# A change to a kernel

A Trainium2 kernel in Tile. Each change is traced through the code before it is run; then its result is given, and at the end why.

## The inputs

From the reference program:

~~~python
D_MODEL = 1024
BATCH = 1
SEQ = 1024
DEPTH = 2
D_MIX = D_MODEL
DN_HEADS = 4
DN_HEAD_DIM = 128
DN_WIDTH = DN_HEADS * DN_HEAD_DIM
DN_CONV = 4
CHUNK = 64
SC_WIDTH = D_MIX - DN_WIDTH
SC_GROUPS = 4
SC_GROUP_DIM = SC_WIDTH // SC_GROUPS
SC_CONV = 3
D_FF = ((8 * D_MODEL + 3 * 256 - 1) // (3 * 256)) * 256
W_IN_COLS = 4 * DN_WIDTH + 2 * DN_HEADS + 3 * SC_WIDTH
EPS = 1e-6
kernel_name = 'hybrid_gdn_shortconv_swiglu'
_drawn_inputs = setup_inputs
def setup_inputs(seed: int = 0) -> dict:
    key = jax.random.key(seed)
    ks = jax.random.split(key, 16)
    f32 = jnp.float32
    def nrm(k, shape, scale):
        return jax.random.normal(k, shape, f32) * scale
    def gain(k, shape):
        return 1.0 + 0.02 * jax.random.normal(k, shape, f32)
    x = nrm(ks[0], (BATCH, SEQ, D_MODEL), 1.0)
    norm1_g = gain(ks[1], (DEPTH, D_MODEL))
    w_in = nrm(ks[2], (DEPTH, D_MODEL, W_IN_COLS), D_MODEL ** -0.5)
    dn_conv_w = nrm(ks[3], (DEPTH, DN_CONV, 3 * DN_WIDTH), DN_CONV ** -0.5)
    dn_a_log = jnp.log(jax.random.uniform(ks[4], (DEPTH, DN_HEADS), f32, 1.0, 16.0))
    dt = jnp.exp(jax.random.uniform(ks[5], (DEPTH, DN_HEADS), f32, math.log(1e-3), math.log(1e-1)))
    dn_dt_bias = dt + jnp.log(-jnp.expm1(-dt))
    dn_norm_g = gain(ks[6], (DEPTH, DN_HEAD_DIM))
    sc_conv_w = nrm(ks[7], (DEPTH, SC_CONV, SC_WIDTH), SC_CONV ** -0.5)
    sc_norm_g = gain(ks[8], (DEPTH, SC_WIDTH))
    w_out = nrm(ks[9], (DEPTH, D_MIX, D_MODEL), D_MIX ** -0.5)
    norm2_g = gain(ks[10], (DEPTH, D_MODEL))
    ffn_w_gate = nrm(ks[11], (DEPTH, D_MODEL, D_FF), D_MODEL ** -0.5)
    ffn_w_up = nrm(ks[12], (DEPTH, D_MODEL, D_FF), D_MODEL ** -0.5)
    ffn_w_down = nrm(ks[13], (DEPTH, D_FF, D_MODEL), D_FF ** -0.5)
    final_norm_g = gain(ks[14], (D_MODEL,))
    return {'x': x, 'norm1_g': norm1_g, 'w_in': w_in, 'dn_conv_w': dn_conv_w,
            'dn_a_log': dn_a_log, 'dn_dt_bias': dn_dt_bias, 'dn_norm_g': dn_norm_g,
            'sc_conv_w': sc_conv_w, 'sc_norm_g': sc_norm_g, 'w_out': w_out,
            'norm2_g': norm2_g, 'ffn_w_gate': ffn_w_gate, 'ffn_w_up': ffn_w_up,
            'ffn_w_down': ffn_w_down, 'final_norm_g': final_norm_g}
def setup_inputs(seed=0):
    import zlib
    import numpy as np
    out = dict(_drawn_inputs(seed))
    spreads = {}
    factors = {'dn_norm_g': 5.197, 'sc_norm_g': 3.296, 'norm2_g': 3.07, 'final_norm_g': 2.871}
    for name, (base, spread) in spreads.items():
        noise = np.random.default_rng([zlib.crc32(name.encode()), seed]).standard_normal(out[name].shape)
        drawn = base * np.exp(spread * noise) if base else spread * noise
        out[name] = __import__('jax').numpy.asarray(drawn.astype(out[name].dtype))
    for name, factor in factors.items():
        out[name] = (out[name] * factor).astype(out[name].dtype)
    return out
~~~

## The kernel

This version passes the check below. Parts that the changes do not touch are left out, as marked.

~~~python
from contextlib import ExitStack
import concourse.bass as bass
import concourse.tile as tile
from concourse import mybir
from concourse.masks import make_identity
from concourse._compat import with_exitstack
F32 = mybir.dt.float32
F32R = mybir.dt.float32r
I32 = mybir.dt.int32
AF = mybir.ActivationFunctionType
ALU = mybir.AluOpType
AX = mybir.AxisListType
PSUM = bass.MemoryType.PSUM
DRAM = bass.MemoryType.DRAM
P = 128
T = 1024
D = 1024
KD = D // P
HALF = 512
NH = 4
NC = T // P
DFF = 2816
NF = DFF // P
EPS = 1e-6
BASE = 32
LAG, TOK_LAG, SC_LAG, INV_LAG, GATE_LAG = 6, 36, 30, 110, 10
NHB = 32
QORD = ("P1", "P6", "P5", "P2", "P7", "P3", "P4")
ADDS = {"P1": (0,), "P6": (), "P5": (1, 3), "P2": (0,), "P7": (2, 3), "P3": (1,), "P4": (2,)}
BANKS = ("ch0", "ch1", "o0", "o1", "mm", "mm", "aux", "fx")
BT = {"P1": [("h", "h")] * 4, "P2": [("h", "h")] * 4, "P6": [("h", "h")] * 4, "P5": [("h", "h")] * 4,
      "P7": [("k", "q")] * 4, "P3": [("kdec", "v2")] * 4, "P4": [("U", "Y"), ("U", "Y"), ("row", "A"), ("row", "A")]}
BT2 = {"P1": [("h", "h")] * 3, "P5": [("h", "h")] * 3, "P2": [("h", "h")] * 3, "P6": [("h", "h")] * 3,
       "P7": [("k", "q")] * 3, "P3": [("kdec", "v2")] * 3, "P4": [("k", "q"), ("kdec", "v2"), ("h", "h")]}
STG = ("pre", "h", "pre", "h", "pre", "h")
GJ = 3
NG = 3
def dram_ap(t, offset, dims):
    a = t[:]
    return bass.AP(a.tensor, a.offset + offset, dims)
@with_exitstack
def tile_hybrid(ctx, tc, x, norm1_g, w_in, dn_conv_w, dn_a_log, dn_dt_bias, dn_norm_g,
# ... lines 43 to 45 left out
    V, S, G, PE = nc.vector, nc.scalar, nc.gpsimd, nc.tensor
    dma = nc.sync.dma_start
    DEPTH = norm1_g.shape[0]
    const = ctx.enter_context(tc.tile_pool(name="const", bufs=1))
    ring = ctx.enter_context(tc.tile_pool(name="ring", bufs=4))
    hpool = ctx.enter_context(tc.tile_pool(name="hpool", bufs=NHB))
    wp = ctx.enter_context(tc.tile_pool(name="wp", bufs=1))
    prep_ = ctx.enter_context(tc.tile_pool(name="prep", bufs=3))
    sm = ctx.enter_context(tc.tile_pool(name="sm", bufs=2))
    pp = ctx.enter_context(tc.tile_pool(name="pp", bufs=1, space=PSUM))
    SB = {"y": 2, "z": 4, "k": 4, "q": 4, "row": 2, "eta": 1, "sqp": 1, "kdec": 4, "v2": 4, "U": 4, "A": 4,
          "Y": 4, "ub": 1, "yb": 1, "tb": 1, "X": 1, "R": 2, "rr0": 1, "rr1": 1, "vn0": 1, "vn1": 1, "St": 6}
    PS = {"mm": 2, "fx": 1, "aux": 1, "ch0": 1, "ch1": 1, "o0": 1, "o1": 1}
    def sb(tag, name, shape=(P, HALF), dt=F32):
        if tag == "h":
            return hpool.tile([P, HALF], dt, tag=tag, name=name)
        if tag == "pre":
            t = prep_.tile([P, 16 + HALF], dt, tag=tag, name=name)
            return t[0:shape[0], 0:shape[-1]] if len(shape) == 2 else t[:, 0:HALF].rearrange("p (c i) -> p c i", i=shape[-1])
        return wp.tile(list(shape), dt, tag=tag, bufs=SB[tag], name=name)
    def ps_(tag, name, shape=(P, HALF)):
        return pp.tile(list(shape), F32, tag=tag, bufs=PS[tag], name=name)
    dram = ctx.enter_context(tc.tile_pool(name="dram", bufs=1, space=DRAM))
    ident = const.tile([P, P], F32, name="ident")
    make_identity(nc, ident)
    ones1 = const.tile([P, 1], F32, name="ones1")
    G.memset(ones1, 1.0)
    tri = const.tile([P, P], F32, name="tri")
    G.memset(tri, 1.0)
    G.affine_select(out=tri, in_=tri, compare_op=ALU.is_ge, fill=0.0, base=0,
                    pattern=[[1, P]], channel_multiplier=-1)
    n_st1 = DEPTH * (8 + 8 + 48)
    n_st2 = DEPTH * (1 + 12 + 4) + KD
    cst1 = const.tile([P, n_st1], F32, name="cst1")
    cst2 = const.tile([P, n_st2], F32, name="cst2")
    alog = const.tile([P, DEPTH, NH], F32, name="alog")
    dtb = const.tile([P, DEPTH, NH], F32, name="dtb")
    def c_norm1(l, k):
        return cst1[:, l * 8 + k:l * 8 + k + 1]
    def c_norm2(l, k):
        o = DEPTH * 8 + l * 8 + k
        return cst1[:, o:o + 1]
    def c_conv(l, j, c):
        o = DEPTH * 16 + l * 48 + j * 12 + c
        return cst1[:, o:o + 1]
    def c_og(l, k):
        o = l if k < 4 else DEPTH * 13 + l * 4 + (k - 4)
        return cst2[:, o:o + 1]
    def c_sconv(l, j, g):
        o = DEPTH + l * 12 + j * 4 + g
        return cst2[:, o:o + 1]
    xd = dram.tile([P, KD, T], F32, name="xd")
    od = [[dram.tile([P, HALF], F32, name=f"od{k}_{h}") for h in range(2)] for k in range(KD)]
    gd = dram.tile([32, P], F32, name="gd")
    USZ = 129 * 128
    ud = [dram.tile([4 * 129, 128], F32, name=f"ud{i}") for i in range(NH)]
    yd = [dram.tile([4 * 129, 128], F32, name=f"yd{i}") for i in range(NH)]
    wd = [dram.tile([4 * 129, 128], F32, name=f"wd{i}") for i in range(NH)]
    rd = dram.tile([32, P], F32, name="rd")
    hsd = [{q: dram.tile([P, HALF], F32, name=f"hs{p}_{q}") for q in (QORD if p < NG * GJ else QORD[:1] + QORD[3:4] + QORD[5:])}
           for p in range(NF // 2)]
    NB = P // BASE
    def full_ap(t):
        return dram_ap(t, 0, [[128, 128], [USZ, 4], [1, 128]])
    def diag_ap(t):
        return dram_ap(t, 0, [[USZ // NB, 4 * NB], [128, BASE], [1, BASE]])
    def rsqrt(xin, shape, name, stream):
        y = sm.tile(shape, F32, tag=f"rs_y_{stream}", bufs=2, name=f"y_{name}")
        t = sm.tile(shape, F32, tag=f"rs_t_{stream}", bufs=1, name=f"t_{name}")
        h = sm.tile(shape, F32, tag=f"rs_h_{stream}", bufs=1, name=f"h_{name}")
# ... lines 116 to 125 left out
        V.scalar_tensor_tensor(y, t, 1.5 * c, y, ALU.add, ALU.mult)
        return y
    def split_w(view, name, kd=KD, w=P, eng=None, tags=None):
        raw = ring.tile([P, kd, w], F32, tag="raw", bufs=3, name=f"raw_{name}")
        dma(raw, view)
        return split_raw(raw, name, eng, tags)
    def split_raw(raw, name, eng=None, tags=None):
        if tags:
            hi, lo = [sb(t, f"{p}_{name}", list(raw.shape), F32R) for t, p in zip(tags, ("hi", "lo"))]
        else:
            hi = ring.tile(list(raw.shape), F32R, tag="whi", bufs=3, name=f"hi_{name}")
            lo = ring.tile(list(raw.shape), F32R, tag="wlo", bufs=3, name=f"lo_{name}")
        S.copy(hi, raw)
        (eng or V).tensor_tensor(lo, raw, hi.bitcast(F32), ALU.subtract)
        return hi, lo
    last_mm = [None]
    def mm3(ps, w, m, n, tick=None):
        for k in range(n):
            for i, j in ((0, 0), (0, 1), (1, 0)):
                last_mm[0] = PE.matmul(ps, lhsT=w(k)[i], rhs=m(k)[j], start=k + i + j == 0, stop=k + i == n).ins
                if tick:
                    tick()
    def hpair(name, k):
        return [hpool.tile([P, HALF], F32R, tag="h", name=f"h{p}_{name}_{k}") for p in ("hi", "lo")]
    def row_r(ssq, name, stream="n"):
        m = sm.tile([P, 4], F32, tag="rr", bufs=2, name=f"rr_{name}")
        V.tensor_scalar(m, ssq, 1.0 / D, EPS, ALU.mult, ALU.add)
        y = sm.tile([P, 4], F32, tag="rowr", bufs=4, name=f"rowr_{name}")
        V.tensor_copy(y, rsqrt(m, [P, 4], name, stream))
        return y
    def make_h(xs, r, gain, bc, name):
        for c in range(4):
            PE.matmul(bc[:, c * P:(c + 1) * P], lhsT=r[:, c:c + 1].broadcast_to([P, P]), rhs=ident,
                      start=True, stop=True)
        res = []
        for k in range(KD):
            hi, lo = hpair(name, k)
            t = sb("z", f"ht_{name}_{k}")
            V.scalar_tensor_tensor(t, xs(k), gain(k), bc, ALU.mult, ALU.mult)
            S.copy(hi, t)
            (G if k % 2 else V).tensor_tensor(lo, t, hi.bitcast(F32), ALU.subtract)
            res.append((hi, lo))
        return res
    def wsl(w):
        return lambda k: (w[0][:, k, :], w[1][:, k, :])
    XT0 = ["U"] * 4 + ["row", "eta", "row", "sqp"]
    XT1 = ["Y"] * 4 + ["A"] * 4
    pre_w = {}
    def w_in_tile(l, c0, name, w=P):
        key = (l, name)
        if key not in pre_w:
            pre_w[key] = split_w(w_in[l][:, c0:c0 + w].rearrange("(k p) c -> p k c", p=P), name, w=w)
        return pre_w.pop(key)
    def w_in_early(l):
        raw = sm.tile([P, KD, 8], F32, tag="ba_raw", bufs=1, name=f"raw_ba{l}")
        dma(raw, w_in[l][:, 2048:2056].rearrange("(k p) c -> p k c", p=P))
        raws = []
        for c0, name, eng in ((512, f"k{l}_0", G), (0, f"q{l}_0", G), (1024, f"v{l}_0", G)):
            t = ring.tile([P, KD, P], F32, tag="raw", bufs=3, name=f"raw_{name}")
            dma(t, w_in[l][:, c0:c0 + P].rearrange("(k p) c -> p k c", p=P))
            raws.append((t, name, eng))
        def split():
            both = sm.tile([P, KD, 16], F32R, tag="w_ba", bufs=1, name=f"w_ba{l}")
            S.copy(both[:, :, 0:8], raw)
            G.tensor_tensor(both[:, :, 8:16], raw, both[:, :, 0:8].bitcast(F32), ALU.subtract)
            pre_w[l, "ba"] = both
            for t, name, eng in raws:
                pre_w[l, name] = split_raw(t, name, eng)
        return split
    st1 = sb("rr0", "st1", (n_st1, P))
    st2 = sb("rr1", "st2", (n_st2, P))
    xts = []
    for c in range(4):
        xt = sb(("ub", "yb")[c], f"xt_{c}", (P, D)) if c < 2 else \
            ring.tile([P, D], F32, tag=("whi", "wlo")[c - 2], bufs=3, name=f"xt_{c}")
        dma(xt, x[0, c * P:(c + 1) * P, :])
        xts.append(xt)
    split_early = w_in_early(0)
    dma(st1[0:DEPTH * 8, :], norm1_g.rearrange("l (k p) -> (l k) p", p=P))
# ... lines 205 to 217 left out
    XTB = ("ch0", "ch1", "o0", "o1")
    xT = [[sb(XT0[k], f"xT0_{k}") for k in range(KD)], [sb(XT1[k], f"xT1_{k}") for k in range(KD)]]
    ss = sm.tile([P, 4], F32, tag="ss0", name="ss0")
    s2x = sm.tile([P, 4, 2], F32, tag="ss1", bufs=1, name="ss1_0")
    for c, xt in enumerate(xts):
        for kk in range(2):
            sq = sb("v2", f"sq0_{c}_{kk}")
            S.activation(sq, xt[:, kk * HALF:(kk + 1) * HALF], AF.Square, accum_out=s2x[:, c, kk:kk + 1])
        for kk in range(2):
# ... lines 227 to 242 left out
    def x_half1():
        s2x = sm.tile([P, 4, 2], F32, tag="ss1", bufs=1, name="ss1_1")
        for c in range(4):
            for kk in range(2):
                sq = sb("v2", f"sq1_{c}_{kk}")
                S.activation(sq, xp[c][kk], AF.Square, accum_out=s2x[:, c, kk:kk + 1])
                ps = ps_(XTB[(c * 2 + kk) % 4], f"xtp1_{c}_{kk}", (P, 4, P))
# ... lines 250 to 253 left out
        ss = sm.tile([P, 4], F32, tag="ss0", name="ss0_1")
# ... lines 255 to 261 left out
    S.activation(alog, alog, AF.Exp)
    zero = sb("kdec", "zero", (P, 4, P))
    G.memset(zero, 0.0)
    for t in yd + wd:
        dma(full_ap(t), zero)
    for l in range(DEPTH):
        if True:
            w_l = w_in[l]
            hs = [h0, h1]
            sh4 = [P, 4, P]
            def aux(name, shape=(P, HALF)):
                return ps_("aux", name, shape)
            def fx(name, shape=(P, HALF)):
                return ps_("fx", name, shape)
            def bank(tag):
                return lambda name, shape: ps_(tag, name, shape)
            def wcols(c0, n=P):
                return w_l[:, c0:c0 + n].rearrange("(k p) c -> p k c", p=P)
            beta = sm.tile([P, NC, NH], F32, tag="beta", name=f"beta{l}", bufs=1)
            gcum = sm.tile([P, NC, NH], F32, tag="gcum", name=f"gcum{l}", bufs=1)
            neta = sm.tile([P, NC, NH], F32, tag="neta", name=f"neta{l}", bufs=1)
            ngl = sm.tile([P, NC, NH], F32, tag="ngl", name=f"ngl{l}", bufs=1)
            def ba():
# ... lines 285 to 296 left out
                tph = sm.tile([P, NC, 8], F32, tag="ba_tph", bufs=1, name=f"ba_tph{nm}")
                tp = sm.tile([P, NC, 8], F32, tag="ba_tp", bufs=1, name=f"ba_tps{nm}")
# ... lines 299 to 301 left out
                def st(tag):
                    return sm.tile(sh, F32, tag=f"ba_{tag}", bufs=1, name=f"{tag}{nm}")
# ... lines 304 to 328 left out
                grow = sm.tile([32, P], F32, tag="grow", bufs=1, name=f"grow{nm}")
# ... lines 330 to 335 left out
            def spawn(gen, lag=0):
                jobs.append([lag, gen])
            def move(job):
                with tc.issue_after(last_mm[0]):
                    try:
                        job[0] = next(job[1])
                    except StopIteration:
                        jobs.remove(job)
            def tick():
                for job in list(jobs):
                    job[0] -= 1
                    if job[0] <= 0:
                        move(job)
            def drain():
                while jobs:
                    move(min(jobs, key=lambda j: j[0]))
            def proj(w, half, name):
                ps = ps_("mm", f"ps_{name}")
                mm3(ps, wsl(w), lambda k: hs[half][k], KD, tick)
                return ps
            halos = {}
            def halo_of(key):
                if key not in halos:
                    halos[key] = sm.tile([P, 3], F32, tag=f"halo{key}", bufs=1, name=f"halo{key}_{l}")
                return halos[key]
# ... lines 361 to 379 left out
            def kvq(hd, half, ty):
                c0, ch = {"k": (512, 4), "q": (0, 0), "v": (1024, 8)}[ty]
                if (hd, ty) not in kvq_w:
                    kvq_w[hd, ty] = w_in_tile(l, c0 + hd * P, f"{ty}{l}_{hd}")
                nm = f"{ty}{l}_{hd}_{half}"
                ps = proj(kvq_w[hd, ty], half, nm)
                dst = sb({"v": "z"}.get(ty, ty), f"{ty}T_{nm}")
                conv_silu(ps, ch + hd, f"c{ty}{hd}", half, dst, nm)
                units.setdefault((hd, half), {})[ty] = dst
            def sumsq(ps, dst, nm):
                sq = sb("sqp", f"sq{nm}", sh4)
                for c in range(4):
                    S.activation(sq[:, c, :], ps[:, c, :], AF.Square, accum_out=dst[:, c:c + 1])
            def transposed(src, nm, bank):
                t = bank(nm, sh4)
                for c in range(4):
                    PE.transpose(t[:, c, :], src[:, c * P:(c + 1) * P], ident)
                return t
            def s8(tag, nm, bufs=2, n=8):
                return sm.tile([P, n], F32, tag=f"d_{tag}", bufs=bufs, name=f"{tag}_{nm}")
            def key_tok(hd, half):
                nm = f"{l}_{hd}_{half}"
                u, ss = units[hd, half], stat(hd)["ss"]
                ktok = transposed(u["k"], f"ktok_{nm}", aux)
                u["kdec"] = sb("kdec", f"kdec_{nm}", sh4)
                S.copy(u["kdec"], ktok)
                sumsq(ktok, ss[:, half * 4:half * 4 + 4], f"k_{nm}")
            def query_tok(hd, half):
                nm = f"{l}_{hd}_{half}"
                qtok = transposed(units[hd, half]["q"], f"qtok_{nm}", fx)
                sumsq(qtok, stat(hd)["ss"][:, 8 + half * 4:12 + half * 4], f"q_{nm}")
            stats_of = {}
            def stat(hd):
                if hd not in stats_of:
                    nm = f"{l}_{hd}"
                    stats_of[hd] = {"ss": s8("ss", nm, 2, 16), "gl": s8("gl", nm, 3)}
                return stats_of[hd]
# ... lines 417 to 434 left out
                row = sb("row", f"row_{nm}", sh4)
                dma(row, dram_ap(gd, (half * 16 + hd) * P, [[0, P], [NH * P, 4], [1, P]]))
                eta = sb("eta", f"eta_{nm}", sh4)
# ... lines 438 to 447 left out
            def gram(hd, half, slot):
# ... lines 449 to 453 left out
                U = sb("U", f"U_{nm}", sh4)
                A = sb("A", f"A_{nm}", sh4)
# ... lines 456 to 464 left out
                V.tensor_tensor(u["kdec"], u["kdec"], u["kd"].unsqueeze(2).broadcast_to(sh4), ALU.mult)
                u.update(U=U, A=A)
            def value_tok(hd, half):
                nm = f"{l}_{hd}_{half}"
                u = units[hd, half]
                h4 = slice(half * 4, half * 4 + 4)
                vtok = transposed(u["v"], f"vtok_{nm}", aux)
                v2 = sb("v2", f"v2_{nm}", sh4)
                V.scalar_tensor_tensor(v2, vtok, 0.5, u["irk"][:, h4].unsqueeze(2).broadcast_to(sh4),
                                       ALU.mult, ALU.mult)
                u["v2"] = v2
            def invert(g):
                B = BASE
                np_ = 4 * 4 * NB
                ub = sb("ub", f"ub_{l}_{g}", (np_, B, B))
                yb = sb("yb", f"yb_{l}_{g}", (np_, B, B))
                tb = sb("tb", f"tb_{l}_{g}", (np_, B * B // 4))
# ... lines 482 to 497 left out
            def merge(hd, half, slot):
                nm = f"{l}_{hd}_{half}"
                U = units[hd, half]["U"]
                Y = sb("Y", f"Y_{nm}", sh4)
                X = sb("X", f"X_{nm}", (P, 4, 64))
# ... lines 503 to 510 left out
                R = sb("R", f"R32_{nm}", (P, 4, 32))
# ... lines 512 to 528 left out
                R = sb("R", f"R64_{nm}", (P, 4, 64))
# ... lines 530 to 540 left out
                def chp(hd, n, c):
                    return ps_(f"ch{hd % 2}", f"{n}_{l}_{hd}_{half}_{c}", (P, P))
# ... lines 543 to 555 left out
                        V.scalar_tensor_tensor(rr[hd], cp, neta[:, half * 4 + c, hd:hd + 1], u["v2"][:, c, :],
                                               ALU.mult, ALU.add)
# ... lines 558 to 571 left out
                            Sn = sb("St", f"S_{l}_{hd}_{half}_{c}", (P, P))
# ... lines 573 to 591 left out
                    on = sb("v2", f"on_{nm}_{i}", sh4)
# ... lines 593 to 598 left out
            def zproj(hd, half, w):
                nm = f"z{l}_{hd}_{half}"
                ps = proj(w, half, nm)
                th = sb("pre", f"th_{nm}")
                S.activation(th, ps, AF.Tanh, scale=0.5)
                z = sb("z", f"z_{nm}")
                V.scalar_tensor_tensor(z, th, 1.0, ps, ALU.add, ALU.mult)
                units[hd, half]["z"] = z
                gate(hd, half)
            def gate(hd, half):
                u = units[hd, half]
                if "on" not in u or "z" not in u or "gated" in u:
                    return
                u["gated"] = True
                z = u["z"]
                ot = transposed(u["on"].rearrange("p c i -> p (c i)"), f"ot_{l}_{hd}_{half}", aux)
                V.tensor_tensor(z, ot.rearrange("p c i -> p (c i)"), z, ALU.mult)
                dma(od[hd][half][:], z)
            sc_m = sm.tile([P, 4, NC], F32, tag="s_m", bufs=1, name=f"m_sc{l}")
# ... lines 618 to 638 left out
                    def stats_job(y=y, half=half, nm=nm):
                        sumsq(transposed(y, f"sp_{nm}", fx), sc_m[:, g, half * 4:half * 4 + 4], f"_{nm}")
                        yield from ()
                    spawn(stats_job(), SC_LAG)
            def sc_norm():
                nm = f"sc{l}"
                m = sc_m.rearrange("p g c -> p (g c)")
                V.tensor_scalar(m, m, 1.0 / P, EPS, ALU.mult, ALU.add)
                r = rsqrt(m, [P, 32], f"r_{nm}", "s")
                rp = fx(f"rt_{nm}", (32, HALF))
                PE.transpose(rp[:, :P], r, ident)
                rrow = sm.tile([32, P], F32, tag="grow", bufs=1, name=f"rrow_{nm}")
                V.tensor_copy(rrow, rp[:, :P])
                dma(rd[:], rrow)
            def call(fn, *args):
                fn(*args)
                yield from ()
            def head(hd, group):
                order = [(ty, half) for half in range(2) for ty in "kqv"] if hd == 0 else \
                    [(ty, half) for ty in "kqv" for half in range(2)]
                for ty, half in order:
# ... lines 660 to 671 left out
                def finish():
                    head_stats(hd)
                    yield 12
                    for half in range(2):
                        gram(hd, half, (hd % 2) * 2 + half)
                        value_tok(hd, half)
                        yield 24
                    if group is not None:
                        spawn(group, 0)
                spawn(finish(), TOK_LAG)
            def group(g):
                yield 12
                invert(g)
                yield INV_LAG
                for half in range(2):
                    for hd in (2 * g, 2 * g + 1):
                        yield from merge(hd, half, (hd % 2) * 2 + half)
                    yield LAG
                    yield from chain(g, half)
# ... lines 691 to 701 left out
            spawn(call(sc_norm), SC_LAG + 12)
            w = [split_w(wcols(1536 + hd * P), f"z{l}_{hd}") for hd in (2, 3)]
            for half in range(2):
                for i in range(2):
                    zproj(2 + i, half, w[i])
            drain()
        if True:
            last_layer = l + 1 == DEPTH
            def accum_sq(acc, src, d, name):
                if d == 0:
                    S.activation(acc[0], src, AF.Square)
                    return
                sq = sb("z", f"sq_{name}")
                S.activation(sq, src, AF.Square)
                if d + 1 < KD:
                    V.tensor_tensor(acc[0], acc[0], sq, ALU.add)
                else:
                    acc.append(sq)
            def psx(name, shape=(P, HALF)):
                return ps_("fx", name, shape)
            def stats(acc, name):
                sp = psx(f"sp_{name}")
                for c in range(4):
                    for i in range(2):
                        PE.matmul(sp[:, c:c + 1], lhsT=acc[i][:, c * P:(c + 1) * P], rhs=ones1, start=i == 0, stop=i == 1)
                return row_r(sp[:, 0:4], name)
            def split(src, tags, name, eng=V):
                res = []
                for tag, p in zip(tags, ("hi", "lo")):
                    nm = f"{p}_{name}"
                    res.append(hpool.tile([P, HALF], F32R, tag="h", name=nm) if tag == "h"
                               else sb(tag, nm, (P, HALF), F32R))
                S.copy(res[0], src)
                eng.tensor_tensor(res[1], src, res[0].bitcast(F32), ALU.subtract)
                return res
            B = {q: [] for q in QORD}
            cnt = [0, 0, 0]
            class Weights:
                def __init__(self, view, nj, name):
                    self.view, self.nj, self.name = view, nj, name
                    self.m, self.w = [], {}
                    self.load(0)
                    self.split(self.m[0], 2, ("P1", "P2"))
                def load(self, i):
                    self.m.append(ring.tile([P, 2 * self.nj, P], F32, tag="raw", bufs=3, name=f"m{i}_{self.name}"))
                    dma(self.m[i], self.view(i))
                def split(self, src, n, qs):
                    hi = ring.tile([P, n * self.nj, P], F32R, tag="whi", bufs=3, name=f"hi{qs[0]}_{self.name}")
                    lo = ring.tile([P, n * self.nj, P], F32R, tag="wlo", bufs=3, name=f"lo{qs[0]}_{self.name}")
                    S.copy(hi, src)
                    V.tensor_tensor(lo, src, hi.bitcast(F32), ALU.subtract)
                    for i, q in enumerate(qs):
                        self.w[q] = lambda j, i=i: (hi[:, n * j + i, :], lo[:, n * j + i, :])
                def rest(self):
                    for _ in self.parts():
                        pass
                    return self
                def parts(self):
                    self.load(1)
                    m = self.m
                    s = sb(("yb", "ub")[cnt[0] % 2], f"s_{self.name}", (P, 2 * self.nj, P))
                    cnt[0] += 1
                    a11, a12 = [m[0].rearrange("p (j s) c -> p s j c", s=2)[:, i] for i in range(2)]
                    a21, a22 = [m[1].rearrange("p (j s) c -> p s j c", s=2)[:, i] for i in range(2)]
                    s1, s2 = [s.rearrange("p (j s) c -> p s j c", s=2)[:, i] for i in range(2)]
                    G.tensor_tensor(s1, a21, a22, ALU.add)
                    G.tensor_tensor(s2, s1, a11, ALU.subtract)
                    self.split(s, 2, ("P5", "P6"))
                    G.tensor_tensor(a21, a11, a21, ALU.subtract)
                    yield
                    self.split(m[1], 2, ("P7", "P4"))
                    yield
                    G.tensor_tensor(a11, a12, s2, ALU.subtract)
                    self.split(a11, 1, ("P3",))
                    yield
            def prod(q, w, ops, nj, name):
                ps = ps_(BANKS[cnt[1] % 8], f"{q}_{name}")
                cnt[1] += 1
                mm3(ps, w.w[q], lambda j: ops[q][j], nj)
                return ps
            def gu_view(w, p):
                return lambda i: w[l][:, (2 * p + i) * P:(2 * p + i + 1) * P].rearrange("(k p) c -> p k c", p=P)
            SGT = ("U", "U", "eta", "sqp")
            HDT = ("Y", "Y", "A", "A")
            class GateUp:
                def __init__(self, p, up, sg):
                    self.nm = f"{'u' if up else 'g'}{l}_{p}"
                    self.p, self.up, self.sg = p, up, sg
                    self.w = Weights(gu_view(ffn_w_up if up else ffn_w_gate, p), 4, self.nm)
                    self.ps, self.res, self.u2, self.u4 = {}, [None] * 4, None, None
                def step(self, q):
                    ps, nm = self.ps, self.nm
                    ps[q] = prod(q, self.w, B, 4, nm)
                    if q == "P1":
                        self.p1 = sb("z", f"p1_{nm}")
                        S.copy(self.p1, ps["P1"])
                    if q == "P2":
                        self.out(0, "P2", self.p1)
                    if self.u2 is None and "P6" in ps:
                        self.u2 = sb("y", f"u2_{nm}")
                        V.tensor_tensor(self.u2, ps["P6"], self.p1, ALU.add)
                    if self.u4 is None and self.u2 is not None and "P5" in ps:
                        self.u4 = sb("z", f"u4_{nm}")
                        V.tensor_tensor(self.u4, ps["P5"], self.u2, ALU.add)
                    if self.u4 is not None:
                        if "P7" in ps and self.res[3] is None:
                            self.out(3, "P7", self.u4)
                            V.tensor_tensor(self.u2, ps["P7"], self.u2, ALU.add)
                        if "P3" in ps and self.res[1] is None:
                            self.out(1, "P3", self.u4)
                        if "P4" in ps and self.res[2] is None:
                            self.out(2, "P4", self.u2)
                def out(self, o, q, u):
                    t = sb((HDT if self.up else SGT)[o], f"c{o}_{self.nm}")
                    self.res[o] = t
                    V.tensor_tensor(t, self.ps[q], u, ALU.add)
                    if self.up:
                        V.tensor_tensor(t, t, self.sg[o], ALU.mult)
                    else:
                        S.activation(t, t, AF.Silu)
            mats = []
            def mat(i):
                return GateUp(i // 2, i % 2, mats[i - 1].res if i % 2 else None)
            korder = [0, 1, 4, 5, 6, 7, 2, 3]
            os_ = [[], []]
            for half in range(2):
                nm = f"{l}_{half}"
                for i, k in enumerate(korder):
# ... lines 830 to 832 left out
                    if k >= 4:
                        rb = sb("kdec", f"rb_{nm}_{k}")
                        dma(rb, dram_ap(rd, ((k - 4) * NC + half * 4) * P, [[0, P], [1, HALF]]))
                        V.tensor_tensor(ot, ot, rb, ALU.mult)
                    S.activation(oh, ot, AF.Copy, scale=c_og(l, k))
                    V.scalar_tensor_tensor(ol, ot, c_og(l, k), oh.bitcast(F32), ALU.mult, ALU.subtract)
                    os_[half].append((oh, ol))
            hT = [None, None]
            wos = []
            def next_wo():
                n = len(wos)
                if n < 2 * KD:
                    d = n % KD
                    wos.append(split_w(w_out[l][:, d * P:(d + 1) * P].rearrange("(k p) c -> p k c", p=P), f"o{l}_{n}"))
            next_wo()
            next_wo()
            for half in range(2):
                nm = f"{l}_{half}"
                xh = [sb((XT0, XT1)[half][k], f"xh{nm}_{k}") for k in range(KD)]
                hT[half] = xh
                acc = [sb("pre", f"acc2_{nm}")]
                for d in range(KD):
# ... lines 855 to 859 left out
                    xs_ = xd[:, d, half * HALF:(half + 1) * HALF]
                    dma(xo, xs_)
                    V.tensor_tensor(xh[d], ps, xo, ALU.add)
                    accum_sq(acc, xh[d], d, f"2_{nm}_{d}")
                    dma(xs_, xh[d])
                    if half * KD + d == 2 * KD - 2:
                        mats.append(mat(0))
                        mats.append(mat(1))
                        p0, p1 = [m.w.parts() for m in mats]
                        for it in (p0, p0, p1, p0, p1, p1):
                            next(it)
                r = stats(acc, f"n2_{nm}")
                bc = psx(f"bc_{nm}")
                for c in range(4):
                    PE.matmul(bc[:, c * P:(c + 1) * P], lhsT=r[:, c:c + 1].broadcast_to([P, P]), rhs=ident,
                              start=True, stop=True)
                def scaled(k):
                    V.scalar_tensor_tensor(xh[k], xh[k], c_norm2(l, k), bc, ALU.mult, ALU.mult)
                if half == 0:
                    for k in (0, 2, 4, 6, 1, 3, 5, 7):
                        scaled(k)
                        q = "P2" if k % 2 else "P1"
                        B[q].append(split(xh[k], BT[q][k // 2], f"h{q}_{l}_{k}", G))
                else:
                    x0, x1 = hT
                    def opnd(q, j, src, eng=V):
                        B[q].append(split(src, BT[q][j], f"h{q}_{l}_{j}", eng))
                    t2s = []
                    for j in range(4):
                        scaled(2 * j)
                        V.tensor_tensor(x0[2 * j], x1[2 * j], x0[2 * j], ALU.subtract)
                        opnd("P5", j, x0[2 * j], G)
                    for j in range(4):
                        scaled(2 * j + 1)
                        t2 = sb(("pre", "y")[j % 2], f"t2_{l}_{j}")
                        V.tensor_tensor(t2, x1[2 * j + 1], x0[2 * j], ALU.subtract)
                        t2s.append(t2)
                        opnd("P6", j, t2)
                    for j in range(4):
                        V.tensor_tensor(x1[2 * j], x1[2 * j + 1], x1[2 * j], ALU.subtract)
                        opnd("P7", j, x1[2 * j])
            def last_opnds(q):
                for j in range(4):
                    if q == "P4":
                        G.tensor_tensor(hT[0][2 * j + 1], hT[0][2 * j + 1], t2s[j], ALU.subtract)
                    B[q].append(split(hT[0 if q == "P4" else 1][2 * j + 1], BT[q][j], f"h{q}_{l}_{j}", V))
            last_opnds("P3")
            def spill(p, hid):
                b11, b12, b21, b22 = hid
                st = {"P1": b11, "P2": b21, "P3": b22}
                if p < NG * GJ:
                    st["P5"], st["P6"], st["P7"], st["P4"] = [sb(SGT[i], f"t{i}_{l}_{p}") for i in range(4)]
                    G.tensor_tensor(st["P5"], b12, b11, ALU.subtract)
                    G.tensor_tensor(st["P6"], b22, st["P5"], ALU.subtract)
                    G.tensor_tensor(st["P7"], b22, b12, ALU.subtract)
                    G.tensor_tensor(st["P4"], b21, st["P6"], ALU.subtract)
                else:
                    st["P4"] = b12
                for q, t in st.items():
                    dma(hsd[p][q][:], t)
            stage_n = [0]
            def staged(src, name):
                t = sb(STG[stage_n[0] % len(STG)], name)
                stage_n[0] += 1
                dma(t, src[:])
                return t
            def bprep(g, q, ops):
                ops[q] = []
                for j in range(GJ):
                    t = staged(hsd[g * GJ + j][q], f"st{q}_{l}_{g}_{j}")
                    ops[q].append(split(t, BT2[q][j], f"d{q}_{l}_{g}_{j}", G if j == 2 else V))
            NP = NF // 2
            Bd = {}
            for i in range(2 * NP):
                if i == 0:
                    for qs in (("P1", "P2"), ("P5",), ("P6",), ("P7",), ("P3",), ("P4",)):
                        if qs[0] in ("P4",):
                            last_opnds(qs[0])
                        for m in mats[:2]:
                            for q in qs:
                                m.step(q)
                elif i > 1:
                    for q in QORD:
                        mats[i].step(q)
                        if i + 1 == 2 * NP:
                            bprep(0, q, Bd)
                if i + 2 < 2 * NP:
                    mats.append(mat(i + 2))
                    mats[-1].w.rest()
                if i % 2:
                    spill(i // 2, mats[i].res)
            xT = [[None] * KD, [None] * KD]
            def load_x(dp):
                for d in (2 * dp, 2 * dp + 1):
                    for half in range(2):
                        xT[half][d] = sb((XT0, XT1)[half][d], f"xT{l}_{half}_{d}")
                        dma(xT[half][d], xd[:, d, half * HALF:(half + 1) * HALF])
            def xs(k, half, xT=xT):
                return xT[half][k]
            def dn_view(g, dp):
                rows = slice(g * GJ * 2 * P, (g + 1) * GJ * 2 * P)
                return lambda i: ffn_w_down[l][rows, (2 * dp + i) * P:(2 * dp + i + 1) * P].rearrange(
                    "(k p) c -> p k c", p=P)
            u2 = [None] * 4
            def dn_w(n):
                return Weights(dn_view(n // 4, n % 4), GJ, f"d{l}_{n // 4}_{n % 4}").rest()
            ws = [dn_w(0), dn_w(1)]
            load_x(0)
            nxt = {}
            for g in range(NG):
                for dp in range(4):
                    n = g * 4 + dp
                    nm = f"d{l}_{g}_{dp}"
                    if n + 2 < NG * 4:
                        ws.append(dn_w(n + 2))
                    if n < 3:
                        load_x(n + 1)
                    for q in QORD:
                        ps = prod(q, ws[n], Bd, GJ, nm)
                        if q == "P1" and g == 0:
                            u2[dp] = sb("z", f"u2_{nm}")
                            S.copy(u2[dp], ps)
                        elif q in ("P1", "P6"):
                            V.tensor_tensor(u2[dp], u2[dp], ps, ALU.add)
                        for o in ADDS[q]:
# ... lines 985 to 994 left out
            def end(half, acc):
                nonlocal h0, h1
                r = stats(acc[half], f"n1_{l + 1}_{half}")
                if not last_layer:
                    for k in range(KD):
                        dma(xd[:, k, half * HALF:(half + 1) * HALF], xs(k, half))
                    if half == 0:
                        w_in_early(l + 1)()
                    h = make_h(lambda k: xs(k, half), r, lambda k: c_norm1(l + 1, k),
                               psx(f"bc1_{l + 1}_{half}"), f"n1_{l + 1}_{half}")
                    if half == 0:
                        h0 = h
                    else:
                        h1 = h
                    return
                for c in range(4):
                    ts_ = slice(half * HALF + c * P, half * HALF + (c + 1) * P)
                    tl = slice(c * P, (c + 1) * P)
                    xt = ring.tile([P, D], F32, tag="raw", bufs=3, name=f"xo_{half}_{c}")
                    for kk in range(2):
                        ps = ps_(("ch0", "ch1", "o0", "o1")[(c * 2 + kk) % 4], f"fp_{half}_{c}_{kk}", (P, 4, P))
                        for k in range(4):
                            PE.transpose(ps[:, k, :], xg[half][kk * 4 + k][:, tl], ident)
                        xo, pf = xt[:, kk * HALF:(kk + 1) * HALF], ps.rearrange("p k i -> p (k i)")
                        if kk:
                            S.activation(xo, pf, AF.Copy, scale=r[:, c:c + 1])
                        else:
                            V.tensor_scalar(xo, pf, r[:, c:c + 1], None, ALU.mult)
                    dma(out[0, ts_, :], xt)
            tail = list(range(NG * GJ * 2, NF))
            hid = {}
            for half in range(2):
                for m in tail:
                    t = staged(hsd[m // 2][("P1", "P2", "P4", "P3")[half * 2 + m % 2]], f"ft{l}_{half}_{m}")
                    hid[half, m] = split(t, (("k", "q"), ("kdec", "v2"))[m % 2] if half else ("h", "h"), f"f{l}_{half}_{m}", G if m % 2 else V)
            wdn = [split_w(ffn_w_down[l][m * P:(m + 1) * P, :].rearrange("p (k c) -> p k c", c=P), f"d{l}_{m}",
                           tags=None if m > tail[0] else ("ub", "yb")) for m in tail]
            acc = [[sb("pre", f"acc1_{l}_{h}")] for h in range(2)]
            xg = [[], []]
            for half in range(2):
                for d in range(KD):
                    ps = ps_(("mm", "mm", "aux", "ch0", "ch1", "o0", "o1")[cnt[2] % 7], f"pd{l}_{d}_{half}")
                    cnt[2] += 1
                    mm3(ps, lambda i: (wdn[i][0][:, d, :], wdn[i][1][:, d, :]), lambda i: hid[half, tail[i]], len(tail))
                    V.tensor_tensor(xs(d, half), ps, xs(d, half), ALU.add)
                    accum_sq(acc[half], xs(d, half), d, f"1_{l}_{half}_{d}")
                    if last_layer:
                        t = hpool.tile([P, HALF], F32, tag="h", name=f"xg_{half}_{d}")
                        S.activation(t, xs(d, half), AF.Copy, scale=cst2[:, DEPTH * 17 + d:DEPTH * 17 + d + 1])
                        xg[half].append(t)
                end(half, acc)
_INS = ['x', 'norm1_g', 'w_in', 'dn_conv_w', 'dn_a_log', 'dn_dt_bias', 'dn_norm_g', 'sc_conv_w',
        'sc_norm_g', 'w_out', 'norm2_g', 'ffn_w_gate', 'ffn_w_up', 'ffn_w_down', 'final_norm_g']
_OUTS = [((1, 1024, 1024), 'float32')]
def kernel(**inputs):
    import numpy as _np
    import concourse.bacc as _bacc
    import concourse.tile as _tile
    from concourse import mybir as _mybir
    from concourse.bass_utils import run_bass_kernel_spmd as _run
    nc = _bacc.Bacc("TRN2", target_bir_lowering=False, num_devices=1)
    arrays, args = {}, []
    for name in _INS:
        a = _np.ascontiguousarray(inputs[name])
        arrays[f"in_{name}_dram"] = a
        args.append(nc.dram_tensor(f"in_{name}_dram", a.shape, _mybir.dt.from_np(a.dtype), kind="ExternalInput").ap())
    for i, (shape, dtype) in enumerate(_OUTS):
        dt = _mybir.dt.from_np(_np.dtype(dtype))
        args.append(nc.dram_tensor(f"out_{i}_dram", shape, dt, kind="ExternalOutput").ap())
    with _tile.TileContext(nc) as tc:
        tile_hybrid(tc, *args)
    r = _run(nc, [arrays], core_ids=[0])
# ... lines 1067 to 1069 left out
~~~

## The check

Each version is built for the chip and then run in the instruction-level simulator with its race detector on. The run must end, and the outputs must be finite and agree with the reference within bounds. A version can fail by a data race, a semaphore race, a deadlock, NaN or inf, wrong values, a read of memory that it has not written, or a refusal by the build. The simulator fills memory that was never written with NaN and refuses most reads of bytes that still belong to an earlier tile. Tile gives a tile its slot at its first write; tiles of one tag take their slots in the order in which the code first writes them, while other ready work may be reordered; a deadlock over slots is found when the kernel is built. The race detector takes semaphore waits and drains, with what follows from them, as order. Queue order serves between TensorE's matmuls and transposes, except in the row-tile case below; on another engine it does not order a compute instruction's write after an earlier compute instruction's read, whatever the distance. It also counts as data races, when nothing orders them, two engines on one PSUM bank and 32-partition quadrant, reads included; two matmuls from different row tiles of one tiling mode into one bank and quadrant; and two Pool instructions in which different Q7 cores both read or both write the same 16 partitions, the cores being counted from each operand's start partition. A wait on an engine's compute instruction covers its earlier compute instructions. Most reads of SBUF or PSUM bytes last written under another tensor's name are refused, padding included.

## Change 1, to the kernel above

~~~diff
--- before.py
+++ after.py
@@ -54,7 +54,9 @@
     sm = ctx.enter_context(tc.tile_pool(name="sm", bufs=2))
     pp = ctx.enter_context(tc.tile_pool(name="pp", bufs=1, space=PSUM))
     SB = {"y": 2, "z": 4, "k": 4, "q": 4, "row": 2, "eta": 1, "sqp": 1, "kdec": 4, "v2": 4, "U": 4, "A": 4,
-          "Y": 4, "ub": 1, "yb": 1, "tb": 1, "X": 1, "R": 2, "rr0": 1, "rr1": 1, "vn0": 1, "vn1": 1, "St": 6}
+          "Y": 4, "ub": 1, "yb": 1, "rr0": 1, "rr1": 1}
+    PB = {"tb": 1, "X": 1, "R": 2, "vn0": 1, "vn1": 1, "St": 6}
+    phase = [None]
     PS = {"mm": 2, "fx": 1, "aux": 1, "ch0": 1, "ch1": 1, "o0": 1, "o1": 1}
     def sb(tag, name, shape=(P, HALF), dt=F32):
         if tag == "h":
@@ -62,7 +64,11 @@
         if tag == "pre":
             t = prep_.tile([P, 16 + HALF], dt, tag=tag, name=name)
             return t[0:shape[0], 0:shape[-1]] if len(shape) == 2 else t[:, 0:HALF].rearrange("p (c i) -> p c i", i=shape[-1])
+        if tag in PB:
+            return phase[0].tile(list(shape), dt, tag=tag, bufs=PB[tag], name=name)
         return wp.tile(list(shape), dt, tag=tag, bufs=SB[tag], name=name)
+    def pad_phase():
+        G.memset(phase[0].tile([P, 24], F32, tag="pad", name="pad"), 0.0)
     def ps_(tag, name, shape=(P, HALF)):
         return pp.tile(list(shape), F32, tag=tag, bufs=PS[tag], name=name)
     dram = ctx.enter_context(tc.tile_pool(name="dram", bufs=1, space=DRAM))
@@ -129,12 +135,19 @@
         raw = ring.tile([P, kd, w], F32, tag="raw", bufs=3, name=f"raw_{name}")
         dma(raw, view)
         return split_raw(raw, name, eng, tags)
+    turn = [None]
+    def w_pair(shape, name):
+        if turn[0] is not None:
+            turn[0] = (turn[0] + 1) % 4
+            if turn[0] == 3:
+                ts = [phase[0].tile([P, D], F32R, tag=f"w{p}4", bufs=1, name=f"{p}_{name}") for p in ("hi", "lo")]
+                return [t[:, :shape[1] * shape[2]].rearrange("p (k c) -> p k c", c=shape[2]) for t in ts]
+        return [ring.tile(shape, F32R, tag=f"w{p}", bufs=3, name=f"{p}_{name}") for p in ("hi", "lo")]
     def split_raw(raw, name, eng=None, tags=None):
         if tags:
             hi, lo = [sb(t, f"{p}_{name}", list(raw.shape), F32R) for t, p in zip(tags, ("hi", "lo"))]
         else:
-            hi = ring.tile(list(raw.shape), F32R, tag="whi", bufs=3, name=f"hi_{name}")
-            lo = ring.tile(list(raw.shape), F32R, tag="wlo", bufs=3, name=f"lo_{name}")
+            hi, lo = w_pair(list(raw.shape), name)
         S.copy(hi, raw)
         (eng or V).tensor_tensor(lo, raw, hi.bitcast(F32), ALU.subtract)
         return hi, lo
@@ -168,7 +181,7 @@
         return res
     def wsl(w):
         return lambda k: (w[0][:, k, :], w[1][:, k, :])
-    XT0 = ["U"] * 4 + ["row", "eta", "row", "sqp"]
+    XT0 = ["U", "row", "U", "eta", "U", "row", "U", "sqp"]
     XT1 = ["Y"] * 4 + ["A"] * 4
     pre_w = {}
     def w_in_tile(l, c0, name, w=P):
@@ -265,7 +278,7 @@
     for t in yd + wd:
         dma(full_ap(t), zero)
     for l in range(DEPTH):
-        if True:
+        with tc.tile_pool(name=f"mixer{l}", bufs=1, side="right") as phase[0]:
             w_l = w_in[l]
             hs = [h0, h1]
             sh4 = [P, 4, P]
@@ -705,8 +718,10 @@
                 for i in range(2):
                     zproj(2 + i, half, w[i])
             drain()
-        if True:
+            pad_phase()
+        with tc.tile_pool(name=f"ffn{l}", bufs=1, side="right") as phase[0]:
             last_layer = l + 1 == DEPTH
+            turn[0] = 3
             def accum_sq(acc, src, d, name):
                 if d == 0:
                     S.activation(acc[0], src, AF.Square)
@@ -742,12 +757,15 @@
                     self.m, self.w = [], {}
                     self.load(0)
                     self.split(self.m[0], 2, ("P1", "P2"))
+                def again(self):
+                    self.m = []
+                    self.load(0)
+                    return self
                 def load(self, i):
                     self.m.append(ring.tile([P, 2 * self.nj, P], F32, tag="raw", bufs=3, name=f"m{i}_{self.name}"))
                     dma(self.m[i], self.view(i))
                 def split(self, src, n, qs):
-                    hi = ring.tile([P, n * self.nj, P], F32R, tag="whi", bufs=3, name=f"hi{qs[0]}_{self.name}")
-                    lo = ring.tile([P, n * self.nj, P], F32R, tag="wlo", bufs=3, name=f"lo{qs[0]}_{self.name}")
+                    hi, lo = w_pair([P, n * self.nj, P], f"{qs[0]}_{self.name}")
                     S.copy(hi, src)
                     V.tensor_tensor(lo, src, hi.bitcast(F32), ALU.subtract)
                     for i, q in enumerate(qs):
@@ -863,10 +881,10 @@
                     accum_sq(acc, xh[d], d, f"2_{nm}_{d}")
                     dma(xs_, xh[d])
                     if half * KD + d == 2 * KD - 2:
-                        mats.append(mat(0))
-                        mats.append(mat(1))
-                        p0, p1 = [m.w.parts() for m in mats]
-                        for it in (p0, p0, p1, p0, p1, p1):
+                        for i in range(4):
+                            mats.append(mat(i))
+                        parts = [m.w.parts() for m in mats[:2]]
+                        for it in parts:
                             next(it)
                 r = stats(acc, f"n2_{nm}")
                 bc = psx(f"bc_{nm}")
@@ -882,13 +900,13 @@
                         B[q].append(split(xh[k], BT[q][k // 2], f"h{q}_{l}_{k}", G))
                 else:
                     x0, x1 = hT
-                    def opnd(q, j, src, eng=V):
-                        B[q].append(split(src, BT[q][j], f"h{q}_{l}_{j}", eng))
+                    def opnd(q, j, src):
+                        B[q].append(split(src, BT[q][j], f"h{q}_{l}_{j}"))
                     t2s = []
                     for j in range(4):
                         scaled(2 * j)
                         V.tensor_tensor(x0[2 * j], x1[2 * j], x0[2 * j], ALU.subtract)
-                        opnd("P5", j, x0[2 * j], G)
+                        opnd("P5", j, x0[2 * j])
                     for j in range(4):
                         scaled(2 * j + 1)
                         t2 = sb(("pre", "y")[j % 2], f"t2_{l}_{j}")
@@ -901,8 +919,8 @@
             def last_opnds(q):
                 for j in range(4):
                     if q == "P4":
-                        G.tensor_tensor(hT[0][2 * j + 1], hT[0][2 * j + 1], t2s[j], ALU.subtract)
-                    B[q].append(split(hT[0 if q == "P4" else 1][2 * j + 1], BT[q][j], f"h{q}_{l}_{j}", V))
+                        V.tensor_tensor(hT[0][2 * j + 1], hT[0][2 * j + 1], t2s[j], ALU.subtract)
+                    B[q].append(split(hT[0 if q == "P4" else 1][2 * j + 1], BT[q][j], f"h{q}_{l}_{j}"))
             last_opnds("P3")
             def spill(p, hid):
                 b11, b12, b21, b22 = hid
@@ -927,25 +945,32 @@
                 ops[q] = []
                 for j in range(GJ):
                     t = staged(hsd[g * GJ + j][q], f"st{q}_{l}_{g}_{j}")
-                    ops[q].append(split(t, BT2[q][j], f"d{q}_{l}_{g}_{j}", G if j == 2 else V))
+                    ops[q].append(split(t, BT2[q][j], f"d{q}_{l}_{g}_{j}"))
             NP = NF // 2
             Bd = {}
             for i in range(2 * NP):
                 if i == 0:
-                    for qs in (("P1", "P2"), ("P5",), ("P6",), ("P7",), ("P3",), ("P4",)):
-                        if qs[0] in ("P4",):
-                            last_opnds(qs[0])
+                    for m in mats:
+                        m.step("P1")
+                        m.step("P2")
+                    for q in ("P5", "P6", "P7", "P3", "P4"):
+                        if q in ("P7", "P3"):
+                            for it in parts:
+                                next(it)
+                        if q == "P4":
+                            last_opnds(q)
                         for m in mats[:2]:
-                            for q in qs:
-                                m.step(q)
+                            m.step(q)
                 elif i > 1:
                     for q in QORD:
-                        mats[i].step(q)
+                        if i > 3 or q not in ("P1", "P2"):
+                            mats[i].step(q)
                         if i + 1 == 2 * NP:
                             bprep(0, q, Bd)
                 if i + 2 < 2 * NP:
-                    mats.append(mat(i + 2))
-                    mats[-1].w.rest()
+                    if i > 1:
+                        mats.append(mat(i + 2))
+                    (mats[i + 2].w if i > 1 else mats[i + 2].w.again()).rest()
                 if i % 2:
                     spill(i // 2, mats[i].res)
             xT = [[None] * KD, [None] * KD]
@@ -999,6 +1024,7 @@
                     for k in range(KD):
                         dma(xd[:, k, half * HALF:(half + 1) * HALF], xs(k, half))
                     if half == 0:
+                        turn[0] = None
                         w_in_early(l + 1)()
                     h = make_h(lambda k: xs(k, half), r, lambda k: c_norm1(l + 1, k),
                                psx(f"bc1_{l + 1}_{half}"), f"n1_{l + 1}_{half}")
@@ -1026,7 +1052,7 @@
             for half in range(2):
                 for m in tail:
                     t = staged(hsd[m // 2][("P1", "P2", "P4", "P3")[half * 2 + m % 2]], f"ft{l}_{half}_{m}")
-                    hid[half, m] = split(t, (("k", "q"), ("kdec", "v2"))[m % 2] if half else ("h", "h"), f"f{l}_{half}_{m}", G if m % 2 else V)
+                    hid[half, m] = split(t, (("k", "q"), ("kdec", "v2"))[m % 2] if half else ("h", "h"), f"f{l}_{half}_{m}")
             wdn = [split_w(ffn_w_down[l][m * P:(m + 1) * P, :].rearrange("p (k c) -> p k c", c=P), f"d{l}_{m}",
                            tags=None if m > tail[0] else ("ub", "yb")) for m in tail]
             acc = [[sb("pre", f"acc1_{l}_{h}")] for h in range(2)]
@@ -1043,6 +1069,7 @@
                         S.activation(t, xs(d, half), AF.Copy, scale=cst2[:, DEPTH * 17 + d:DEPTH * 17 + d + 1])
                         xg[half].append(t)
                 end(half, acc)
+            pad_phase()
 _INS = ['x', 'norm1_g', 'w_in', 'dn_conv_w', 'dn_a_log', 'dn_dt_bias', 'dn_norm_g', 'sc_conv_w',
         'sc_norm_g', 'w_out', 'norm2_g', 'ffn_w_gate', 'ffn_w_up', 'ffn_w_down', 'final_norm_g']
 _OUTS = [((1, 1024, 1024), 'float32')]
~~~

### Trace

**Step 1. The hunks.**
- Tags `tb`, `X`, `R`, `vn0`, `vn1`, `St` move from `wp` to a per-phase pool `phase[0]`; `pad_phase` writes 24 floats there.
- `w_pair` replaces the hi/lo allocations. When `turn[0]` is set, every fourth pair comes from `phase[0]` under `whi4`/`wlo4` (one slot each), the others from `ring` `whi`/`wlo` (three slots).
- `XT0` is reordered.
- The two `if True:` blocks become pools `mixer{l}` and `ffn{l}`; `turn[0] = 3` at the start of the second.
- `Weights.again` resets `m` and loads part 0 anew.
- At output index 14, four GateUp objects are built instead of two, and each of two `parts` generators advances once.
- Several splits move from G to V, and one subtraction of `last_opnds` too.
- The loop at `i == 0` does P1 and P2 for four mats and advances `parts` at P7 and P3.
- `turn[0] = None` before `w_in_early`; `pad_phase` at the end.

**Step 2. Are the moved tags used only while a mixer pool is open?** `sb("tb", ...)` is in `invert`, `X` and `R` in `merge`, `St` in `chain`. All run as jobs inside the mixer block, and `drain()` precedes `pad_phase()`. The printed prologue uses `rr0` and `rr1`, which stay in `SB`. No printed line uses a moved tag outside; bodies partly left out are not judged.

**Step 3. Space.** `tb` is 256 floats, 1 KiB; `X` 1 KiB; `R` two of 1 KiB; `St` six of 512 B; `vn0` and `vn1` have unseen shapes. The ffn pool holds 4 + 4 KiB plus 96 B. The move is close to neutral and the full total cannot be formed, so the sum is skipped.

**Step 4. Engines of the moved splits.** The moved splits on V read SBUF fp32 and write SBUF float32r tiles, as other splits on V do. `G.memset` on `pad` writes SBUF. Nothing here touches PSUM from GpSimd.

**Step 5. `XT0`.** Counts are U 4, row 2, eta 1, sqp 1, which match `SB`. In `last_opnds("P4")`, j=2 splits `x0[5]` (row) into a row tile. `x0[1]`, also row, is freed by the j=0 split, so a slot exists. At j=3, `x0[5]` has been consumed. This closes.

**Step 6. Which pool does each pair get?** `turn[0] = 3`, so the first call gives 0. Calls 0 to 15 are the `w_out` pairs: two `next_wo()` up front, the rest in lines left out, capped by `if n < 2 * KD`. Taking all 16 as made by index 14:
- calls 16, 17, 18 (P1/P2 of mats 0, 1, 2): turns 0, 1, 2, ring;
- call 19 (P1/P2 of mat 3): turn 3, phase;
- call 20 (P5/P6 of mat 0): turn 0, ring;
- call 21 (P5/P6 of mat 1): turn 1, ring;
- call 22 (P7/P4 of mat 0): turn 2, ring;
- call 23 (P7/P4 of mat 1): phase.

If one `w_out` pair were made later, mat 1's P5/P6 and mat 0's P7/P4 would be calls 20 and 21, both still ring.

**Step 7. The `raw` tag, three slots.** In code order after `w_out`: mat0.m0, mat1.m0, mat2.m0, mat3.m0, mat0.m1, mat1.m1.
- mat2.m0 and mat3.m0 are read only by their P1/P2 split, since `again` does `self.m = []` and reloads. They free soon: mat 3's split waits for the `whi4` slot of `w_out` pair 15, which the matmuls of index 15 release without needing mat 3.
- mat0.m0 is held until the third advance: `G.tensor_tensor(a11, a12, s2, ALU.subtract)` and `self.split(a11, 1, ("P3",))`.
- mat1.m0 is held likewise.
- mat0.m1 is held until the second advance: `self.split(m[1], 2, ("P7", "P4"))`.

After mat0.m1 is loaded, all three slots are taken. mat1.m1, loaded by the first advance of the second generator, is a fourth live tile.

**Step 8. Can one of the three come free for mat1.m1?** The earliest to go is mat0.m1. Its last readers are the S copy into call 22's `whi` tile and the V subtraction into call 22's `wlo` tile. The code reaches those at `if q in ("P7", "P3")`, after call 21.

Call 21's first writes are `S.copy(hi, src)` into `whi` and a V subtraction into `wlo`, with `src` the sum tile `s` of mat 1. That is made by `G.tensor_tensor(s1, a21, a22, ALU.add)`, whose inputs are mat1.m1.

Tiles of one tag are first written in code order, so call 22's `whi` cannot be written before call 21's. The cycle is:
- the mat1.m1 load waits for the release of mat0.m1;
- that release waits for the first write of call 22;
- that write comes after the first write of call 21;
- that one needs `s` of mat 1, hence mat1.m1.

**Step 9. Is there a way round?** mat0.m0 is freed by the P3 split of mat 0, a later `ring` pair, so it lies further behind. mat1.m0 needs mat 1's own parts. The old order `(p0, p0, p1, p0, p1, p1)` did mat 0's P7/P4 split before mat 1's load, which released mat0.m1 in time. The new one runs `for it in parts: next(it)`, one advance each. The cycle would break if calls 21 and 22 lay under different tags, but step 6 puts both in `ring`. The scheduler's freedom to move other ready work does not help, because none of the blocked work is ready.

**Step 10. Remaining places.** For `Y`, mat1 and mat3 write output 0 early, mat1 writes output 1, and two P4 lo tiles follow: five for four slots. mat1's output 0 is read in `spill` by a DMA and by `G.tensor_tensor(st["P5"], b12, b11, ...)`, which do not need the P4 lo tiles, so it can free; this is tight but shows no cycle. For `z`, four `p1` tiles fill the four slots, and mat 0's frees once its P6 sum is made. `sg` is `mats[i - 1].res`, the same list object that mat 2 fills before mat 3 reads it. In `end(0)`, `turn[0] = None` precedes the early mixer weights, so they take ring slots that outlive the ffn pool safely.

**Step 11. Weighing.** Of these places only the cycle of step 8 fails, in layer 0 and on every schedule that keeps the per-tag order. A deadlock over slots is found when the kernel is built, before any race or value can be seen. The forecast is a deadlock on `raw` against `whi`; the residual doubt is the left-out lines that create and consume the `w_out` pairs.

Verdict before the run: it deadlocks (chance of passing: 9 in 100).

### Result

The version deadlocked.

~~~text
DeadlockException: Deadlock detected!
Tile m1_u0_0_5373 (needed by I-5374, InstDMACopy from kernel.py::766) is waiting for a slot of tag 'raw' of pool 'ring' (bufs=3); all of that tag's slots are held by m0_g0_0_5339, m0_u0_0_5345, m1_g0_0_5363.
Tile hi_hP4_0_2_5812 (needed by I-5814, InstTensorCopy from kernel.py::749) is waiting for a slot of tag 'row' of pool 'wp' (bufs=2); all of that tag's slots are held by xh0_0_1_4692, xh0_0_5_4696.
Tile hi_dP1_0_0_0_8529 (needed by I-8531, InstTensorCopy from kernel.py::749) is waiting for a slot of tag 'h' of pool 'hpool' (bufs=32); all of that tag's slots are held by hi_hP1_0_0_5033, hi_hP1_0_2_5038, hi_hP1_0_4_5043, hi_hP1_0_6_5048, hi_hP2_0_1_5053, hi_hP2_0_3_5058, hi_hP2_0_5_5063, hi_hP2_0_7_5068, hi_hP5_0_0_5447, hi_hP5_0_1_5453, hi_hP5_0_2_5459, hi_hP5_0_3_5465, hi_hP6_0_0_5472, hi_hP6_0_1_5479, hi_hP6_0_2_5486, hi_hP6_0_3_5493, lo_hP1_0_0_5034, lo_hP1_0_2_5039, lo_hP1_0_4_5044, lo_hP1_0_6_5049, lo_hP2_0_1_5054, lo_hP2_0_3_5059, lo_hP2_0_5_5064, lo_hP2_0_7_5069, lo_hP5_0_0_5448, l [cut]
If the tiles on a line above must be live at the same time, raise bufs= for their tag or give some of them another tag.
  line 1091, in kernel: with _tile.TileContext(nc) as tc:
~~~

## Trying a fix

Steps 7 and 8 found this fault: the first line's `m1_u0` waits while `m0_g0`, `m0_u0` and `m1_g0` hold all three `raw` slots. The repair must reach gate matrix 0's `("P7", "P4")` split before matrix 1's `self.load(1)`; the later advances must then skip that one.

~~~diff
--- before.py
+++ after.py
@@ -885,5 +885,5 @@
                             mats.append(mat(i))
                         parts = [m.w.parts() for m in mats[:2]]
-                        for it in parts:
+                        for it in (parts[0], parts[0], parts[1]):
                             next(it)
                 r = stats(acc, f"n2_{nm}")
@@ -956,5 +956,5 @@
                     for q in ("P5", "P6", "P7", "P3", "P4"):
                         if q in ("P7", "P3"):
-                            for it in parts:
+                            for it in parts[q == "P7":]:
                                 next(it)
                         if q == "P4":
~~~

Matrix 0's P7/P4 pair now takes the `ring` slot that matrix 1's P1/P2 steps release, so `m1_g0` frees before `m1_u0` is loaded. Matrix 1's P5/P6 pair takes matrix 2's slot. Each generator still advances three times and the pair count is unchanged. The tight `Y`, `row` and `sqp` chains appear to close. The remaining doubt is the unseen `w_out` lines, the space total, and faults that the deadlock hid. Chance of passing: 77 in 100.

The patched version passed the check.

The run confirms that the `raw` deadlock is gone and that no other fault shows in the simulator; the patched version was not run on a chip. The patch cures the fault. It gives up one part of the change: matrix 0's P7/P4 split is again issued at output index 14, with two advances there instead of one. The first advance of matrix 1 stays there. The two hunks were run only together.

## Why change 1 failed

The rule that decides the case is stated with the check: tiles of one tag are first written in the order in which the code writes them, so a free `whi` slot does not help a later pair while an earlier one waits for its source. Before the change, the order `(p0, p0, p1, p0, p1, p1)` put the split that frees a `raw` tile ahead of the load that needs its slot.

On a chip. The build stops while the instructions are being ordered, so no program exists and nothing reaches a chip.

The trace in hindsight. The trace reached the cause in steps 7 and 8, and its verdict held.

One number in step 6 is false. A `w_out` pair made later must still come before the matmuls of index 15 that use it, and so before mat 0's P7/P4 split, which would stay call 22 (turn 2, ring) and not become call 21. Mat 1's P5/P6 would be call 20, so both pairs would still lie in ring. Step 6 said that its count of `w_out` pairs rested on left-out lines.

Step 5's "a slot exists" assumes that the j=0 split can run; in the failing version that split is likely held up behind the stalled P3. The `row` and `h` lines were no separate faults, since the patched version passes with those tags untouched. The tight `Y` and `z` counts of step 10 do not stop the patched version either, which keeps four early mats.

To carry over. When generators that load and split tiles are re-interleaved, count the live tiles of the load tag after each advance, and check that the split which frees one does not stand, in the order of its own output tag, behind a split that needs the waiting load.
